# A change to a kernel

A Trainium2 kernel in raw Bass. Each change is traced through the code before it is run; then its result is given, and at the end why.

## The inputs

From the reference program:

~~~python
D_MODEL = 1024
BATCH = 1
SEQ = 256
DEPTH = 1
GRID_W = 64
CTX_LEN = 256
MIX_W = D_MODEL
POOL_W = MIX_W // 2
SSM_W = MIX_W - POOL_W
POOL_WINDOWS = (2, 4, 8, 16)
POOL_GROUPS = len(POOL_WINDOWS)
POOL_GW = POOL_W // POOL_GROUPS
SSM_GROUP = 16
SSM_GROUPS = SSM_W // SSM_GROUP
SSM_STATE = 64
N_EXPERTS = 32
N_EXPERT_GROUPS = 4
EXPERTS_PER_GROUP = N_EXPERTS // N_EXPERT_GROUPS
TOP_K = 2
D_EXPERT = D_MODEL // 2
ROUTE_BLOCK = 128
EPS = 1e-6
DT_MIN = 0.001
DT_MAX = 0.1
N_MOD = 6
kernel_name = "hybrid_pool_s5_moe_prefix_dit"
_drawn_inputs = setup_inputs
def setup_inputs(seed: int = 0) -> dict:
    key = jax.random.key(seed)
    ks = jax.random.split(key, 32)
    nrm = lambda k, shape, s: jax.random.normal(k, shape, jnp.float32) * s
    D = D_MODEL
    G, P, I = SSM_GROUPS, SSM_STATE, SSM_GROUP
    a_im_init = jnp.broadcast_to(math.pi * jnp.arange(P, dtype=jnp.float32), (DEPTH, 2, G, P))
    return {
        "x": nrm(ks[0], (BATCH, SEQ, D), 1.0),
        "c": nrm(ks[1], (BATCH, D), 1.0),
        "ctx": nrm(ks[2], (BATCH, CTX_LEN, D), 1.0),
        "c_ctx": nrm(ks[3], (D,), 1.0),
        "w_mod": nrm(ks[4], (DEPTH, D, N_MOD * D), 0.5 * D ** -0.5),
        "b_mod": nrm(ks[5], (DEPTH, N_MOD * D), 0.02),
        "g_mix": 1.0 + nrm(ks[6], (DEPTH, D), 0.02),
        "g_ffn": 1.0 + nrm(ks[7], (DEPTH, D), 0.02),
        "w_in": nrm(ks[8], (DEPTH, D, MIX_W), D ** -0.5),
        "w_out": nrm(ks[9], (DEPTH, MIX_W, D), MIX_W ** -0.5),
        "w_pool": nrm(ks[10], (DEPTH, POOL_GROUPS, POOL_GW, POOL_GW), POOL_GW ** -0.5),
        "s_pool": 1.0 + nrm(ks[11], (DEPTH, POOL_W), 0.02),
        "ssm_a_re": -0.5 + nrm(ks[12], (DEPTH, 2, G, P), 0.01),
        "ssm_a_im": a_im_init + nrm(ks[13], (DEPTH, 2, G, P), 0.01),
        "ssm_log_dt": jax.random.uniform(ks[14], (DEPTH, 2, G), jnp.float32, math.log(DT_MIN), math.log(DT_MAX)),
        "ssm_b_re": nrm(ks[15], (DEPTH, 2, G, P, I), (2 * I) ** -0.5),
        "ssm_b_im": nrm(ks[16], (DEPTH, 2, G, P, I), (2 * I) ** -0.5),
        "ssm_c_re": nrm(ks[17], (DEPTH, 2, G, I, P), (2 * P) ** -0.5),
        "ssm_c_im": nrm(ks[18], (DEPTH, 2, G, I, P), (2 * P) ** -0.5),
        "ssm_d": nrm(ks[19], (DEPTH, SSM_W), 1.0),
        "w_glu": nrm(ks[20], (DEPTH, SSM_W, SSM_W), SSM_W ** -0.5),
        "b_glu": nrm(ks[21], (DEPTH, SSM_W), 0.02),
        "w_router": nrm(ks[22], (D, N_EXPERTS), D ** -0.5),
        "b_router": nrm(ks[23], (N_EXPERTS,), 0.01),
        "w_gate": nrm(ks[24], (DEPTH, N_EXPERTS, D, D_EXPERT), D ** -0.5),
        "w_up": nrm(ks[25], (DEPTH, N_EXPERTS, D, D_EXPERT), D ** -0.5),
        "w_down": nrm(ks[26], (DEPTH, N_EXPERTS, D_EXPERT, D), D_EXPERT ** -0.5),
        "g_final": 1.0 + nrm(ks[27], (D,), 0.02),
    }
def setup_inputs(seed=0):
    import zlib
    import numpy as np
    out = dict(_drawn_inputs(seed))
    spreads = {}
    factors = {'ctx': 47.864,
     'c_ctx': 29.344,
     'g_mix': 3.061,
     's_pool': 3.651,
     'ssm_a_re': 62.56,
     'ssm_a_im': 19.977,
     'ssm_log_dt': 27.597,
     'ssm_b_re': 24.272,
     'ssm_b_im': 29.68,
     'ssm_c_re': 58.885,
     'ssm_c_im': 23.416,
     'b_glu': 46.817,
     'g_final': 9.646,
     'g_ffn': 4.044}
    for name, (base, spread) in spreads.items():
        noise = np.random.default_rng([zlib.crc32(name.encode()), seed]).standard_normal(out[name].shape)
        drawn = base * np.exp(spread * noise) if base else spread * noise
        out[name] = __import__('jax').numpy.asarray(drawn.astype(out[name].dtype))
    for name, factor in factors.items():
        out[name] = (out[name] * factor).astype(out[name].dtype)
    return out
~~~

## The kernel

This version passes the check below. Parts that the changes do not touch are left out, as marked.

~~~python
from contextlib import ExitStack
import numpy as np
import concourse.bass as bass
from concourse import mybir
ALU = mybir.AluOpType
ACT = mybir.ActivationFunctionType
AX = mybir.AxisListType
F32 = mybir.dt.float32
I32 = mybir.dt.int32
P = 128
GRID = 64
WINDOWS = (2, 4, 8, 16)
L = 8
SG = 16
SLOTS = 32
BIG = 65536.0
HUGE = 1e30
EPS = 1e-6
MAGIC = 12582912.0
TWO_PI = 6.283185307179586
PI_A = 6.28125
PI_B = float(np.float32(int((TWO_PI - PI_A) * 2 ** 21) / 2 ** 21))
PI_C = float(np.float32(TWO_PI - PI_A - PI_B))
C_ID, C_UP, C_ONE, C_IOTA, C_STACK, C_COLS = 0, 128, 256, 384, 512, 544
V_C, V_CC, V_GM, V_GF, V_SP, V_D, V_BG, V_B2, V_A = 0, 8, 16, 24, 32, 36, 40, 44, 52
V_COLS = V_A + 3 * 32
def shape_constants():
    k = np.zeros((P, C_COLS), np.float32)
    k[:, C_ID:C_ID + P] = np.eye(P)
    k[:, C_UP:C_UP + P] = np.triu(np.ones((P, P)), 1)
    k[:, C_ONE:C_ONE + P] = 1.0
    k[:, C_IOTA:C_IOTA + 4 * SLOTS] = np.arange(4 * SLOTS) % SLOTS
    k[:, C_STACK:C_STACK + 32] = np.tile(np.eye(32), (4, 1))
    return k
def pooling_matrices():
    t = np.arange(P)
    m = np.zeros((P, len(WINDOWS), P), np.float32)
    for g, w in enumerate(WINDOWS):
        row, at = t // GRID, t % GRID
        lo, hi = np.maximum(at - w // 2, 0), np.minimum(at + w // 2, GRID)
        inside = (row[:, None] == row[None, :]) & (at[:, None] >= lo[None, :]) & (at[:, None] < hi[None, :])
        m[:, g] = inside / (hi - lo)[None, :].astype(np.float32) - np.eye(P)
    return m.reshape(P, -1)
def hybrid_block(nc, x, ctx, w_mod, columns, ssm_bc, b_mod_rows, w_in, w_out, w_pool, w_glu, w_router, b_router,
                 w_gate, w_up, w_down, g_final, consts, pool_consts, out):
    D = x.shape[2]
    KD = D // P
    T = x.shape[1]
    NT = T // P
    NE = w_router.shape[1]
    NGRP = 4
    EPG = NE // NGRP
    F = w_gate.shape[3]
    FC = F // P
    NC = T // L
    DG = 32
    GP = 16
    with ExitStack() as stack:
        def sb(name, floats, dt=F32):
            return stack.enter_context(nc.sbuf_tensor(name, [P, floats], dt))
        sems = {}
        def S(name):
            if name not in sems:
                sems[name] = stack.enter_context(nc.semaphore(name))
            return sems[name]
        wts = sb("wts", 2 * 12288)
        ra = sb("ra", 8192)
        rc = sb("rc", 8192)
        cb = sb("cb", 4096)
        ut = sb("ut", 2048)
        r2 = sb("r2", 2048)
# ... lines 72 to 79 left out
        small = sb("small", 48)
        pairs = sb("pairs", 2, I32)
        ms, rstd, mhalf = small[:, 0:4], small[:, 4:8], small[:, 8:9]
        ms2, rstd2 = small[:, 12:16], small[:, 16:20]
        ps = stack.enter_context(nc.psum_tensor("ps", [P, 8, 512], F32))
        ident = cst[:, C_ID:C_ID + P]
        upper = cst[:, C_UP:C_UP + P]
        ones = cst[:, C_ONE:C_ONE + P]
        iota = cst[:, C_IOTA:C_IOTA + 4 * SLOTS]
        stack4 = cst[:, C_STACK:C_STACK + NE]
        wm = [wts[:, 0:2048], wts[:, 2048:4096], r2[:, :]]
        wm0 = wm + [wts[:, 20480:22528], wts[:, 22528:24576], ra[:, 4096:6144], ra[:, 6144:8192], wm[0]]
        ST = wts[:, 4096:12288].rearrange("p (d r g m) -> p d r g m", d=2, r=2, g=GP)
        WB = wts[:, 12288:12288 + 8192].rearrange("p (k n) -> p k n", k=KD)
        TT = ra[:, 4096:8192].rearrange("p (t n) -> p t n", t=L)
        E = wts[:, 4096:4608]
        tA, tB = cb[:, 1024:1536], cb[:, 1536:2048]
        tC, tD = ra[:, 3072:3328], ra[:, 3328:3584]
        wpool = wts[:, 7232:7744].rearrange("p (g n) -> p g n", g=4)
        wo_pool = wts[:, 7744:11840].rearrange("p (k n) -> p k n", k=4)
        wo_ssm = wts[:, 12288:16384].rearrange("p (k n) -> p k n", k=4)
        wglu = wts[:, 16384:18432].rearrange("p (k n) -> p k n", k=4)
        cat = wts[:, 18432:20480].rearrange("p (k t) -> p k t", k=KD)
        xc = ra[:, 0:4096].rearrange("p (t d) -> p t d", t=4)
        hT = ra[:, 4096:8192].rearrange("p (k t) -> p k t", k=KD)
        U8 = ra[:, 0:2048].rearrange("p (g q h c) -> p g q h c", g=8, q=4, h=2)
        SS = wts[:, 20480:24576]
        HP = ra[:, 2048:4096].rearrange("p (r g c) -> p r g c", r=2, g=DG)
        SA = rc[:, :].rearrange("p (d r g s j) -> p d r g s j", d=2, r=2, g=GP, s=L)
        MO = rc[:, :].rearrange("p (d r g n) -> p d r g n", d=2, r=2, g=GP)
        Br = cb[:, 0:1024].rearrange("p (d r g j) -> p d r g j", d=2, r=2, g=GP)
        CT = cb[:, 1024:2048].rearrange("p (d r g j) -> p d r g j", d=2, r=2, g=GP)
        BC = cb[:, 0:2048]
        pmat = cb[:, 512:1024].rearrange("p (g t) -> p g t", g=4)
        uP = cb[:, 2048:3072].rearrange("p (t n) -> p t n", t=NT)
        pT = cb[:, 3072:4096].rearrange("p (g t) -> p g t", g=4)
        tmpv = ut[:, 1024:2048].rearrange("p (n w) -> p n w", w=32)
        UTs = ut[:, :].rearrange("p (s q h c) -> p s q h c", s=L, q=4, h=2)
        KS = cb[:, 2048:3072].rearrange("p (d q s j) -> p d q s j", d=2, q=4, s=L)
        KT = ra[:, 2048:3072].rearrange("p (d n) -> p d n", d=2)
        modrow = mr[:, :].rearrange("p (r n) -> p r n", r=3)
        LP = lam[:, :].rearrange("p (k r g) -> p k r g", k=9, r=2)
        PW = pws[:, :].rearrange("p (d r g s) -> p d r g s", d=2, r=2, g=GP)
        silc = sil[:, :].rearrange("p (k m) -> p k m", k=KD)
        MC = mcol[:, :].rearrange("p (v k q) -> p v k q", v=6, k=KD)
        wrt = ut[:, 1024:1024 + KD * NE].rearrange("p (k e) -> p k e", k=KD)
        acc = cb[:, 0:2048]
        ysb = rc[:, 0:1024]
        ysum = rc[:, 1024:2048].rearrange("p (q t c) -> p q t c", q=4, t=L)
        G = rc[:, 2048:3072].rearrange("p (q t c) -> p q t c", q=4, t=L)
        sg = rc[:, 3072:4096].rearrange("p (q t c) -> p q t c", q=4, t=L)
        g1b = cb[:, 3072:4096]
        g2b = ra[:, 6656:7680]
        gfb = r2[:, 0:1024]
# ... lines 134 to 145 left out
        silg = ra[:, 6144:6656].rearrange("p (b f s) -> p b f s", b=2, f=FC)
        oS = cb[:, 0:2048].rearrange("p (n d) -> p n d", n=4)
        PT = cb[:, 2592:2848].rearrange("p (t n) -> p t n", t=NT)
        Pm = cb[:, 2848:3104].rearrange("p (t e s) -> p t e s", t=NT, e=4)
        PG = cb[:, 3104:3360].rearrange("p (t e s) -> p t e s", t=NT, e=4)
        rt = cb[:, 2048:4096]
        NCOL = 4 * NE + 4
        posx = ut[:, 0:NT * NCOL].rearrange("p (t e) -> p t e", t=NT)
        wx = ut[:, 512:512 + NT * NCOL].rearrange("p (t e) -> p t e", t=NT)
        A1 = aux[:, 0:16].rearrange("p (k q) -> p k q", q=2)
        tmp32 = [aux[:, 32 + 32 * n:64 + 32 * n] for n in range(4)]
        pw_re = [cb[:, 128 * k:128 * k + 64] for k in range(4)] + [ra[:, 3584:3648], ra[:, 3712:3776]]
        pw_im = [cb[:, 128 * k + 64:128 * k + 128] for k in range(4)] + [ra[:, 3648:3712], ra[:, 3776:3840]]
        CBv = cb[:, 2048:4096].rearrange("p (d r g m) -> p d r g m", d=2, r=2, g=GP)
        SSv = SS.rearrange("p (n w) -> p n w", w=64)
        (T_ARE, T_AIM, T_LDT, T_DT, T_ADT, T_MAG, T_SIN, T_SHF, T_ANG, T_TH, T_K, T_D1, T_D2, T_T1, T_T2, T_KR,
         T_KI) = range(17)
        def tv(n):
            return vt[:, V_A + 32 * n:V_A + 32 * n + 32] if n <= T_LDT else tmpv[:, n, :]
# ... lines 165 to 182 left out
        u_dram = nc.dram_tensor("u_scratch", [P, 2048], F32).ap()
        block = stack.enter_context(nc.Block())
        def gu_load(eng, b, e, half, which="gate up"):
            at = slice(4 * F * half, 4 * F * half + 4 * F)
            for name, dst, src in (("gate", Wg, w_gate), ("up", Wu, w_up)):
                if name in which:
                    eng.dma_start(dst[b].rearrange("p k f -> p (k f)")[:, at],
                                  src[0, e].rearrange("(p k) f -> p (k f)", k=KD)[:, at]).then_inc(S(f"gu_in{b}{half}"), 16)
        def down_load(eng, four, half, which=range(4)):
            at = slice(2 * D * half, 2 * D * half + 2 * D)
            for j in which:
                eng.dma_start(Wd[j].rearrange("p k d -> p (k d)")[:, at],
                              w_down[0, four(j)].rearrange("(p k) d -> p (k d)", k=FC)[:, at]).then_inc(S(f"down_in{half}"), 16)
        def down_load_one(eng, four, f):
            for j in range(4):
                eng.dma_start(Wd[j][:, f, :], w_down[0, four(j)].rearrange("(p k) d -> p k d", k=FC)[:, f, :]).then_inc(S(f"down_one{f}"), 16)
        def store(eng, t, h):
            eng.dma_start(out[0, t * P:(t + 1) * P, 512 * h:512 * (h + 1)],
                          xn2[:, t, 512 * h:512 * (h + 1)]).then_inc(S("out_done"), 16)
        @block.sync
        def _(sp):
# ... lines 204 to 217 left out
            def mod_chunk(r, k):
                n = r * KD + k
                if n >= 2 * KD + 3:
                    sp.wait_ge(S("mod2_used"), n - 2 * KD - 2)
                else:
                    sp.wait_ge(S("mod_used"), {8: 3, 9: 8, 10: 2}.get(n, n - 2))
                sp.dma_start(wm[n % 3], w_mod[0, k * P:(k + 1) * P, 2048 * r:2048 * (r + 1)]).then_inc(S(f"wmod_in{n % 3}"), 16)
# ... lines 225 to 242 left out
            for t in range(L):
                if t:
                    sp.dma_start(TT[0:SG * t, t, :], KT[SG * (L - 1 - t):SG * (L - 1), 0, :]).then_inc(S("toep_in"), 16)
                sp.dma_start(TT[SG * t:P, t, :], KT[0:SG * (L - t), 1, :]).then_inc(S("toep_in"), 16)
            sp.dma_start(wglu, w_glu[0].rearrange("(k p) n -> p k n", p=P)).then_inc(S("wglu_in"), 16)
            sp.dma_start(wo_ssm, w_out_v[:, 4:8, :]).then_inc(S("wo_ssm_in"), 16)
# ... lines 249 to 272 left out
            def second_two(i):
                for b in range(2):
                    for half in range(2):
                        sp.wait_ge(S("gu_half"), 8 * i + 2 * b + half + 1)
                        gu_load(sp, b, (4 * i + 2 + b) % NE, half)
            def downs(i, half):
                sp.wait_ge(S("down_mm" if half else "down_half"), 4 * i if half else i)
                down_load(sp, lambda j: (4 * i + j) % NE, half)
            def next_two(i):
                for b in range(2):
                    for half in range(2):
                        sp.wait_ge(S("gu_half"), 8 * i + 4 + 2 * b + half + 1)
                        gu_load(sp, b, (4 * i + 4 + b) % NE, half)
# ... lines 286 to 304 left out
        def _(gp):
            gp.memset(cb[:, 2048:4096], 0.0).then_inc(S("cb_zero"), 1)
            gp.wait_ge(S("mhalf_set"), 1)
            for t in range(4):
# ... lines 309 to 314 left out
            for a in range(2):
                for r in range(2):
                    for d in range(2):
                        gp.tensor_scalar(CBv[64 * a:64 * a + 64, d, r, :, 16 * a:16 * a + 16], CT[64 * a:64 * a + 64, d, r],
                                         1.0 if r == 0 else -1.0, None, ALU.mult).then_inc(S("cb_part"), 1)
                        gp.wait_ge(S("cb_part"), 4 * a + 2 * r + d + 1)
            gp.sem_inc(S("cb_ready"), 1)
            gp.wait_ge(S("mod_col"), 1)
            gp.tensor_tensor(A1, MC[:, 1, :, :], vt[:, V_GM:V_GM + 8].unsqueeze(2).broadcast_to([P, KD, 2]),
                             ALU.mult).then_inc(S("a1_ready"), 1)
            steps = [0]
            def step(ins):
                steps[0] += 1
                ins.then_inc(S("pw_step"), 1)
                gp.wait_ge(S("pw_step"), steps[0])
            gp.wait_ge(S("sa_ready"), 2)
            pr, pi = LP[:, 8, 0, :], LP[:, 8, 1, :]
            for k in range(6):
                if k:
# ... lines 334 to 336 left out
                    gp.tensor_tensor(tmp32[1], a_i, m_i, ALU.mult)
                    gp.tensor_tensor(tmp32[2], a_r, m_i, ALU.mult)
                    step(gp.tensor_tensor(tmp32[3], a_i, m_r, ALU.mult))
                    gp.tensor_tensor(tmp32[0], tmp32[0], tmp32[1], ALU.subtract)
                    step(gp.tensor_tensor(tmp32[2], tmp32[2], tmp32[3], ALU.add))
                    pr, pi = tmp32[0], tmp32[2]
                if k == 4:
                    gp.wait_ge(S("x_t"), KD)
                gp.tensor_copy(pw_re[k][:, 0:32], pr)
                gp.tensor_copy(pw_re[k][:, 32:64], pr)
                gp.tensor_scalar(pw_im[k][:, 0:32], pi, -1.0, None, ALU.mult)
                step(gp.tensor_copy(pw_im[k][:, 32:64], pi))
            gp.sem_inc(S("pw_ready"), 1)
            gp.wait_ge(S("sa_ready"), 4)
            gp.dma_start(pmat, pool_consts.rearrange("p (g t) -> p g t", g=4)).then_inc(S("pmat_in"), 16)
            gp.wait_ge(S("pool_mm"), 1)
            gp.dma_start(brb, b_router.rearrange("(a d) -> a d", a=1).broadcast_to([P, NE])).then_inc(S("br_in"), 16)
            gp.wait_ge(S("ysum_ready"), 4)
            gp.dma_start(wrt, w_router.rearrange("(p k) e -> p k e", k=KD)).then_inc(S("wr_in"), 16)
            for t in range(2 * NT):
                if t == NT:
                    gp.wait_ge(S("mod2_used"), KD)
                    gp.dma_start(gfb, g_final.rearrange("(a d) -> a d", a=1).broadcast_to([P, D])).then_inc(S("gf_in"), 16)
                gp.wait_ge(S("ms2_ready"), t + 1)
                gp.tensor_tensor(rstd2[:, t:t + 1], ms2[:, t:t + 1], mhalf, ALU.pow).then_inc(S("rstd2_ready"), 1)
        @block.tensor
        def _(pe):
            def mod_chunk(r, k, bank):
                n = r * KD + k
                if k == 0:
                    pe.wait_ge(S("bmod_in"), 16)
# ... lines 368 to 379 left out
            def mod_turn(r, bank):
                pe.wait_ge(S("modrow"), r + 1)
                for b in range(4):
                    mm = pe.transpose(ps[:, bank, 128 * b:128 * b + 128], modrow[:, r, 128 * b:128 * b + 128], ident)
                mm.then_inc(S("mod_t"), 1)
            def turn_sa(d, r, part):
                pe.wait_ge(S("sa_ready"), 2 * d + r + 1)
                for g4 in part:
                    n = 8 * d + 4 * r + g4
                    if n == 9:
                        pe.wait_ge(S("ks_copy"), 1)
                    elif n >= 2 and n != 8:
                        pe.wait_ge(S("st_copy"), n - 1)
                    for g in range(4):
                        mm = pe.transpose(ps[:, (n + 1) % 2, 128 * g:128 * g + 128],
                                          SA[:, d, r, 4 * g4 + g].rearrange("p s j -> p (s j)"), ident)
                    mm.then_inc(S("sa_t"), 1)
            def turn_x(k):
                if k == 3:
                    pe.wait_ge(S("st_copy"), 7)
                elif k >= 4:
                    pe.wait_ge(S("ht_ready"), 2 * (k - 3))
                for t in range(4):
                    mm = pe.transpose(ps[:, (5, 6, 7, 1)[k % 4], 128 * t:128 * t + 128], xc[:, t, P * k:P * k + P], ident)
                mm.then_inc(S("x_t"), 1)
# ... lines 405 to 419 left out
            def lag_kernels(d):
                pe.wait_ge(S("cb_ready"), 1)
                pe.wait_ge(S("st_copy"), (8, 15)[d])
                for q in range(4):
                    for r in range(2):
                        for g in range(4):
                            mm = pe.matmul(ps[32 * g:32 * g + 32, d, 128 * q:128 * q + 128], CBv[:, d, r, 4 * q + g, :],
                                           SA[:, d, r, 4 * q + g].rearrange("p s j -> p (s j)"),
                                           start=(r == 0), stop=(r == 1), skip_group_check=True)
                mm.then_inc(S("kk_mm"), 1)
            def turn_kernels():
                pe.wait_ge(S("ks_ready"), 1)
                for d in range(2):
                    for q in range(4):
                        mm = pe.transpose(ps[:, d, 128 * q:128 * q + 128], KS[:, d, q].rearrange("p s j -> p (s j)"), ident)
                    mm.then_inc(S("kt_t"), 1)
            def u_ssm(q):
                if q == 3:
                    pe.wait_ge(S("u_ssm_ev"), 1)
                for k in range(KD):
                    if q == 0:
                        pe.wait_ge(S("ht_ready"), 2 * k + 2)
                    mm = pe.matmul(ps[:, 4 + q % 3, :], WB[:, k, 512 + P * q:512 + P * q + P], hT[:, k, :],
                                   start=(k == 0), stop=(k == KD - 1))
                    if q == 0 and k < 4:
                        turn_x(k + 4)
                mm.then_inc(S("u_ssm_mm"), 1)
            def u_pool(t):
                for k in range(KD):
                    mm = pe.matmul(ps[:, t, :], hT[:, k, 256 + P * t:256 + P * t + P], WB[:, k, 0:512],
                                   start=(k == 0), stop=(k == KD - 1))
                mm.then_inc(S("u_pool_mm"), 1)
# ... lines 452 to 502 left out
            for g in range(4):
                mm = pe.matmul(ps[:, g // 2, 256 * (g % 2):256 * (g % 2) + 256], wpool[:, g, :], pT[:, g, :],
                               start=True, stop=True, skip_group_check=True)
            mm.then_inc(S("pool_mm"), 1)
# ... lines 507 to 514 left out
            for g in range(8):
                for q in range(4):
                    grp = 8 * q + g
                    pe.matmul(ps[32 * q:32 * q + 32, 4 + g % 2, 128 * (g // 2):128 * (g // 2) + 128], U8[:, g, q, 1, :],
                              TT[:, :, SG * grp:SG * grp + SG], start=(g < 2), stop=False, skip_group_check=True)
            def spread(v_r, j0, bank):
                for h in range(2):
                    j = j0 + h
                    mm = pe.matmul(ps[:, bank + h, :], ones[32 * j:32 * j + 1, :], modrow[32 * j:32 * j + 1, v_r, :],
                                   start=True, stop=True)
                mm.then_inc(S("spread_mm"), 1)
            pe.wait_ge(S("modrow"), 2)
            pe.wait_ge(S("s_ev"), 8)
            spread(1, 0, 6)
            pe.wait_ge(S("hp_ready"), 1)
            for m in range(4):
                for d in range(2):
                    for r in range(2):
                        for q in range(4):
                            for a in range(2):
                                g = 2 * m + a
                                mm = pe.matmul(ps[32 * q:32 * q + 32, 4 + a, 128 * m:128 * m + 128],
                                               HP[64 * a:64 * a + 64, r, 16 * d + 4 * q + m, :],
                                               MO[64 * a:64 * a + 64, d, r, 4 * q + m, :],
                                               start=False, stop=(d == 1 and r == 1), skip_group_check=True)
            mm.then_inc(S("y_mm"), 1)
            pe.wait_ge(S("g1_ready"), 1)
            spread(1, 2, 6)
            pe.wait_ge(S("ysb_ready"), 1)
            for t in range(L):
                mm = pe.transpose(ps[:, 4 + t // 4, 128 * (t % 4):128 * (t % 4) + 128], ysb[:, P * t:P * t + P], ident)
# ... lines 546 to 577 left out
            def start_outputs(t):
                pe.wait_ge(S("x2_ready"), t + 1)
                for n in (2 * t, 2 * t + 1):
                    mm = pe.matmul(ps[:, n, :], ident, x2[:, t, 512 * (n % 2):512 * (n % 2) + 512], start=True, stop=False,
                                   skip_group_check=True)
                if t == NT - 1:
                    mm.then_inc(S("outs_started"), 1)
# ... lines 585 to 621 left out
            BANKS = (6, 7, 4, 5)
            def gather(r):
                for k in (2 * r, 2 * r + 1):
                    for t in range(NT):
                        o = ps[:, BANKS[r], 256 * (k % 2):256 * (k % 2) + 256].rearrange("p (e t s) -> p t e s", e=4, t=NT)[:, t]
                        mm = pe.matmul(o, h2P[:, t, k, :], Pm[:, t], start=True, stop=True, skip_group_check=True)
                mm.then_inc(S("gather_mm"), 1)
            def scatter(h, stop=False):
                for t in range(NT):
                    mm = pe.matmul(ps[:, 2 * t + h, :], PT[:, t, :], oS[:, 2 * h + t, :], start=False, stop=stop, skip_group_check=True)
                return mm
# ... lines 633 to 657 left out
            def turn_hidden(i, j):
                pe.wait_ge(S("gu_copy"), 4 * i + j + 1)
                if j >= 2:
                    pe.wait_ge(S("hid_ready"), 4 * i + j - 1)
                for f in range(FC):
                    mm = pe.transpose(ps[:, 6 + j % 2, P * f:P * f + P], gu[:, j % 2, P * f:P * f + P], ident)
                mm.then_inc(S("hid_turn"), 1)
            def turn_gates(i):
                pe.wait_ge(S("gates"), i + 1)
                pe.wait_ge(S("gu_copy"), 4 * i + 4)
                for t in range(NT):
                    mm = pe.transpose(ps[:, 5, P * t:P * t + P], PG[:, t].rearrange("p e s -> p (e s)"), ident)
                mm.then_inc(S("pt_turn"), 1)
# ... lines 671 to 720 left out
        def _(act):
# ... lines 722 to 739 left out
            def copy_st(d, r):
                for n in range(8 * d + 4 * r, 8 * d + 4 * r + 4):
                    act.wait_ge(S("sa_t"), n + 1)
                    act.copy(ST[:, d, r, 4 * (n % 4):4 * (n % 4) + 4, :],
                             ps[:, (n + 1) % 2, :].rearrange("p (g m) -> p g m", g=4)).then_inc(S("st_copy"), 1)
            copy_st(0, 0)
            copy_st(0, 1)
            def mod_rows(r, bank):
                act.wait_ge(S("mod_used"), KD * (r + 1))
                act.copy(modrow[:, r, :], ps[:, bank, :]).then_inc(S("modrow"), 1)
            def mod_columns(bank):
                act.wait_ge(S("mod_t"), 1)
                v = ps[:, bank, :].rearrange("p (b j m) -> p j b m", b=4, j=4)
                o = mcol[:, 0:32].rearrange("p (j b q) -> p j b q", j=4, b=4)
                for j in (2, 3):
                    mm = act.activation(o[:, j], v[:, j, :, 0:2], ACT.Identity, bias=ones[:, 0:1])
                mm.then_inc(S("mod_col"), 1)
                for j in (0, 1):
                    mm = act.copy(o[:, j], v[:, j, :, 0:2])
                mm.then_inc(S("mod_col"), 1)
# ... lines 760 to 768 left out
            def u_evacuate(q):
                act.wait_ge(S("u_ssm_mm"), q + 1)
                for h in range(2):
                    mm = act.copy(UTs[:, :, q, h, :], ps[:, 4 + q % 3, 256 * h:256 * h + 256].rearrange("p (c s) -> p s c", s=L))
                mm.then_inc(S("u_ssm_ev"), 1)
                act.wait_ge(S("u_ssm_ev"), q + 1)
                act.dma_start(u_dram.rearrange("p (s q n) -> p s q n", s=L, q=4)[:, :, q],
                              ut[:, :].rearrange("p (s q n) -> p s q n", s=L, q=4)[:, :, q]).then_inc(S(f"u_out{q // 2}"), 16)
# ... lines 777 to 800 left out
            take_states(1)
            def up_copy(t):
                act.wait_ge(S("u_pool_mm"), t + 1)
                act.copy(uP[:, t, :], ps[:, t, :]).then_inc(S("uP_copy"), 1)
            up_copy(0)
            up_copy(1)
            mod_rows(1, 7)
            act.wait_ge(S("window_mm"), 1)
            act.copy(pT, ps[:, 2:4, :].rearrange("p a (g t) -> p (a g) t", g=2)).then_inc(S("pT_copy"), 1)
            act.wait_ge(S("pool_mm"), 1)
            for g in range(4):
                mm = act.activation(cat[:, g, :], ps[:, g // 2, 256 * (g % 2):256 * (g % 2) + 256], ACT.Copy,
                                    scale=vt[:, V_SP + g:V_SP + g + 1])
            mm.then_inc(S("cat_pool"), 1)
            act.wait_ge(S("spread_mm"), 1)
            act.copy(g1b, ps[:, 6:8, :].rearrange("p a n -> p (a n)")).then_inc(S("g1_ready"), 1)
            act.wait_ge(S("y_mm"), 1)
            for a in range(2):
                mm = act.copy(ysb.rearrange("p (t g a i) -> p a g t i", g=4, a=2, t=L)[:, a],
                              ps[:, 4 + a, :].rearrange("p (g t i) -> p g t i", g=4, t=L))
            mm.then_inc(S("ysb_ready"), 1)
            act.wait_ge(S("spread_mm"), 2)
            act.copy(sh2b, ps[:, 6:8, :].rearrange("p a n -> p (a n)")).then_inc(S("sh2_ready"), 1)
            for q in range(4):
                act.wait_ge(S("ysum_ready"), q + 1)
                act.activation(G[:, q], ysum[:, q], ACT.Gelu_apprx_tanh).then_inc(S("gelu"), 1)
            for m in range(4):
                act.wait_ge(S("glu_mm"), m // 2 + 1)
                act.activation(sg[:, m], ps[:, 4 + m // 2, 256 * (m % 2):256 * (m % 2) + 256].rearrange("p (t c) -> p t c", t=L),
                               ACT.Sigmoid, bias=vt[:, V_BG + m:V_BG + m + 1]).then_inc(S("sig_ready"), 1)
            for t in range(NT):
# ... lines 832 to 850 left out
            BANKS = (6, 7, 4, 5)
            def take_gathered(n, r):
                act.wait_ge(S("gather_mm"), n + r + 1)
                act.copy(xm[:, 2 * r:2 * r + 2], ps[:, BANKS[r], :].rearrange("p (k e s) -> p k e s", k=2, e=4)).then_inc(S("xm_ready"), 1)
            def take_gate_up(i, j):
                act.wait_ge(S("gu_half"), 8 * i + 2 * j + 2)
                act.copy(gu[:, j % 2, :].rearrange("p (f q) -> p q f", f=FC),
                         ps[:, 4 + j % 2, :].rearrange("p (q f) -> p q f", f=FC)).then_inc(S("gu_copy"), 1)
            def silu(i, j):
                act.wait_ge(S("hid_turn"), 4 * i + j + 1)
                act.activation(silg[:, j % 2], ps[:, 6 + j % 2, :].rearrange("p (f n) -> p f n", f=FC)[:, :, 0:2 * SLOTS],
                               ACT.Silu).then_inc(S("silg_ready"), 1)
            def four(i):
                take_gate_up(i, 0)
                take_gate_up(i, 1)
                silu(i, 0)
                take_gate_up(i, 2)
                silu(i, 1)
                take_gate_up(i, 3)
                silu(i, 2)
                silu(i, 3)
                act.wait_ge(S("pt_turn"), i + 1)
                act.copy(PT, ps[:, 5, 0:T].rearrange("p (t n) -> p t n", t=NT)).then_inc(S("pt_copy"), 1)
# ... lines 874 to 893 left out
        def _(dve):
            chain = [0]
            def link(ins):
                chain[0] += 1
                ins.then_inc(S("dve_link"), 1)
                dve.wait_ge(S("dve_link"), chain[0])
            def tt(o, a, b, op):
                return dve.tensor_tensor(o, a, b, op)
# ... lines 902 to 948 left out
            for r in range(2):
                dve.tensor_copy(PW[:, 0, r], LPv[:, 0, r, :, 0:L][:, :, ::-1])
                link(dve.tensor_copy(PW[:, 1, r], LPv[:, 1, r, :, 0:L]))
            dve.wait_ge(S("bc_in"), 16)
            for d in range(2):
                kr = tv(T_KR)[:, 16 * d:16 * d + 16].unsqueeze(2).broadcast_to([P, GP, SG])
                ki = tv(T_KI)[:, 16 * d:16 * d + 16].unsqueeze(2).broadcast_to([P, GP, SG])
                br_, bi_ = Br[:, d, 0], Br[:, d, 1]
                t = ps[:, 2, 0:256].rearrange("p (g j) -> p g j", g=GP)
# ... lines 958 to 961 left out
                link(tt(bi_, bi_, kr, ALU.mult))
                tt(br_, br_, t, ALU.subtract)
                link(tt(bi_, bi_, u, ALU.add))
            dve.sem_inc(S("bbar_ready"), 1)
            def powers_times(dst, pw, m, d, sign_im, done):
                    for rr in range(2):
                        for h in range(2):
                            g = slice(8 * h, 8 * h + 8)
                            pr = pw[:, d, 0, g].unsqueeze(3).broadcast_to([P, 8, L, SG])
                            pi = pw[:, d, 1, g].unsqueeze(3).broadcast_to([P, 8, L, SG])
                            mr_ = m[:, d, 0, g].unsqueeze(2).broadcast_to([P, 8, L, SG])
                            mi_ = m[:, d, 1, g].unsqueeze(2).broadcast_to([P, 8, L, SG])
                            o = dst[:, d, rr, g]
                            t = ps[:, 2:4, :].rearrange("p a (g s j) -> p (a g) s j", g=4, s=L)
                            if rr == 0:
                                tt(o, pr, mr_, ALU.mult)
                                link(tt(t, pi, mi_, ALU.mult))
                                ins = tt(o, o, t, ALU.subtract)
                            else:
                                tt(o, pr, mi_, ALU.mult)
                                link(tt(t, pi, mr_, ALU.mult))
                                if sign_im > 0:
                                    ins = tt(o, o, t, ALU.add)
                                else:
                                    ins = dve.scalar_tensor_tensor(o.rearrange("p g s j -> p (g s j)"), o.rearrange("p g s j -> p (g s j)"), -1.0,
                                                                   t.rearrange("p g s j -> p (g s j)"), ALU.mult, ALU.subtract)
                            if h == 0:
                                link(ins)
                        ins.then_inc(S(done), 1)
                        dve.wait_ge(S(done), 2 * d + rr + 1)
            for d in range(2):
                powers_times(SA, PW, Br, d, 1, "sa_ready")
            def take_kernels(d):
                dve.wait_ge(S("kk_mm"), d + 1)
                dve.tensor_copy(KS[:, d].rearrange("p q s j -> p (q s j)"), ps[:, d, :]).then_inc(S("ks_copy"), 1)
            take_kernels(0)
            for r in range(2):
                dve.tensor_copy(PW[:, 0, r], LPv[:, 0, r, :, 1:L + 1])
                link(dve.tensor_copy(PW[:, 1, r], LPv[:, 1, r, :, 1:L + 1][:, :, ::-1]))
            MOv = MO.rearrange("p d r g (s j) -> p d r g s j", s=L)
            dve.wait_ge(S("sa_t"), 8)
            powers_times(MOv, PW, CT, 0, -1, "mo_half")
            take_kernels(1)
            dve.wait_ge(S("ks_copy"), 2)
            tt(KS[:, 1, :, 0, :], KS[:, 1, :, 0, :], KS[:, 0, :, L - 1, :], ALU.add).then_inc(S("ks_ready"), 1)
            dve.wait_ge(S("sa_t"), 16)
            powers_times(MOv, PW, CT, 1, -1, "mo_half")
            dve.wait_ge(S("mo_half"), 4)
            dve.sem_inc(S("mo_ready"), 1)
            dve.wait_ge(S("pw_ready"), 1)
            def half(v, h):
                return v.rearrange("p n (x h g) -> p n x h g", x=4, h=2)[:, :, :, h, :]
            def factor(v, h, n):
                return v.rearrange("p (x h g) -> p x h g", x=4, h=2)[:, :, h, :].unsqueeze(1).broadcast_to([P, n, 4, 8])
            def advance(steps, h):
                views = []
                for prev, cur, k, n, a, b in steps:
                    pv, cv = half(prev, h), half(cur, h)
                    av = a[:, 0:32 * n].rearrange("p (n x g) -> p n x g", n=n, x=4)
                    bv = b[:, 0:32 * n].rearrange("p (n x g) -> p n x g", n=n, x=4)
                    fi = factor(pw_im[k], h, n)
                    for r in range(2):
                        tt(bv[:, :, 2 * r:2 * r + 2], pv[:, :, 2 * (1 - r):2 * (1 - r) + 2], fi[:, :, 2 * r:2 * r + 2], ALU.mult)
# ... lines 1025 to 1034 left out
            for h in range(2):
                dve.wait_ge(S("s_ev"), 4 * h + 4)
                for lv in range(5):
                    n, st = 16 >> lv, 1 << lv
                    steps = [(SSv[:, st - 1:32:2 * st], SSv[:, 2 * st - 1:32:2 * st], (0, 1, 3, 4, 5)[lv], n, tA, tB)]
                    if lv < 3:
                        steps.append((S4[:, lv, 8:16], S4[:, lv + 1, 8:16], 0, 8, tC, tD))
                    advance(steps, h)
            def pair(v):
                return v.rearrange("p n (r g) -> p n r g", r=2)
# ... lines 1045 to 1047 left out
            for n in range(7):
                prev = Ev[:, n]
                tt(tB[:, 0:64].rearrange("p (r g) -> p r g", r=2), prev.rearrange("p (r g) -> p r g", r=2)[:, ::-1, :],
                   pw_im[3].rearrange("p (r g) -> p r g", r=2), ALU.mult)
                link(tt(tA[:, 0:64], prev, pw_re[3], ALU.mult))
                link(tt(tA[:, 0:64], tA[:, 0:64], S4[:, 3, 8 + n], ALU.add))
                link(tt(Ev[:, n + 1], tA[:, 0:64], tB[:, 0:64], ALU.add))
            dve.wait_ge(S("toep_in"), 16 * (2 * L - 1))
            HPd = [HP[:, :, 0:16, :].rearrange("p r g (b k) -> p k b r g", k=4),
                   HP[:, :, 16:32, ::-1].rearrange("p r g (b k) -> p k b r g", k=4)]
            a8, b8 = tA.rearrange("p (n w) -> p n w", w=64), tB.rearrange("p (n w) -> p n w", w=64)
            for k in range(4):
                if k == 0:
# ... lines 1061 to 1063 left out
                for r in range(2):
                    tt(b8[:, :, 32 * r:32 * r + 32], Ev[:, :, 32 * (1 - r):32 * (1 - r) + 32],
                       pw_im[k - 1][:, 32 * r:32 * r + 32].unsqueeze(1).broadcast_to([P, 8, 32]), ALU.mult)
                link(tt(a8, Ev, pw_re[k - 1].unsqueeze(1).broadcast_to([P, 8, 64]), ALU.mult))
                link(tt(a8, a8, S4[:, k - 1, 8:16], ALU.add))
                for d in range(2):
                    ins = tt(HPd[d][:, k], pair(a8)[:, :, :, 16 * d:16 * d + 16], pair(b8)[:, :, :, 16 * d:16 * d + 16], ALU.add)
                if k < 3:
                    link(ins)
            ins.then_inc(S("hp_ready"), 1)
            def mod_sum(k):
                n = 2 * KD + k
                dve.wait_ge(S(f"wmod_in{n % 3}"), 16 * ((n - KD) // 3 + 1))
                w = silc[:, k, 0:1]
                if k == 0:
                    dve.tensor_scalar(acc, wm[n % 3], w, None, ALU.mult).then_inc(S("mod2_used"), 1)
                else:
                    dve.wait_ge(S("mod2_used"), k)
                    dve.scalar_tensor_tensor(acc, wm[n % 3], w, acc, ALU.mult, ALU.add).then_inc(S("mod2_used"), 1)
            dve.wait_ge(S("window_mm"), 1)
            dve.wait_ge(S("hp_ready"), 1)
            for k in range(3):
                mod_sum(k)
            dve.wait_ge(S("y_t"), 1)
            yv = ps[:, 4:6, :].rearrange("p a (t q c) -> p q (a t) c", t=4, q=4)
            for q in range(4):
                dve.scalar_tensor_tensor(ysum[:, q], UTs[:, :, q, 1, :], vt[:, V_D + q:V_D + q + 1], yv[:, q],
                                         ALU.mult, ALU.add).then_inc(S("ysum_ready"), 1)
            for k in range(3, 6):
                mod_sum(k)
            for m in range(4):
                dve.wait_ge(S("sig_ready"), m + 1)
                tt(cat[:, 4 + m, :].rearrange("p (c t) -> p t c", t=L), G[:, m], sg[:, m], ALU.mult).then_inc(S("cat_ssm"), 1)
            for k in range(6, KD):
                mod_sum(k)
            dve.wait_ge(S("g1_ready"), 1)
            def residual(t, at, n):
                tmp = ra[:, 5120 + 1024 * t + at:5120 + 1024 * t + at + n]
                v = ps[:, 2 * t:2 * t + 2, :].rearrange("p a n -> p (a n)")[:, at:at + n]
                link(tt(tmp, v, g1b[:, at:at + n], ALU.mult))
                return tt(x2[:, t, at:at + n], x2[:, t, at:at + n], tmp, ALU.add)
            def norm(t):
                dve.wait_ge(S("ss2_ready"), t + 1)
                dve.tensor_scalar(ms2[:, t:t + 1], ms2[:, t:t + 1], 1.0 / D, EPS, ALU.mult, ALU.add).then_inc(S("ms2_ready"), 1)
                dve.wait_ge(S("rstd2_ready"), t + 1)
                dve.wait_ge(S("a2b_ready"), 1)
                link(dve.scalar_tensor_tensor(hn[:, t, :], x2[:, t, :], rstd2[:, t:t + 1], A2b, ALU.mult, ALU.mult))
                dve.wait_ge(S("sh2_ready"), 1)
                tt(h2P[:, t].rearrange("p k q -> p q k"), hn[:, t, :].rearrange("p (q k) -> p q k", k=KD),
                   sh2b.rearrange("p (q k) -> p q k", k=KD), ALU.add).then_inc(S("h2_rows"), 1)
# ... lines 1114 to 1116 left out
            dve.wait_ge(S("cat_ssm"), 4)
            tt(A2diag.rearrange("p (k q) -> p k q", k=KD), ident.unsqueeze(1).broadcast_to([P, KD, P]),
               A2.unsqueeze(2).broadcast_to([P, KD, P]), ALU.mult).then_inc(S("a2_diag"), 1)
            dve.wait_ge(S("mix_mm"), 2)
            dve.wait_ge(S("xres_in0"), 16)
# ... lines 1122 to 1134 left out
            dve.wait_ge(S("score"), 1)
            link(tt(sel, sc, brb.unsqueeze(1).broadcast_to([P, NT, NE]), ALU.add))
            for t in range(NT):
                for g in range(NGRP):
# ... lines 1139 to 1141 left out
            def first_best(dst, score, rank, n):
                link(dve.tensor_reduce(best, score, AX.X, ALU.max))
                for t in range(NT):
                    ins = dve.scalar_tensor_tensor(dst[:, t], score[:, t], best[:, t:t + 1], rank, ALU.is_equal, ALU.mult)
                link(ins)
                link(dve.tensor_reduce(best, dst, AX.X, ALU.max))
                link(tt(dst, dst, best.unsqueeze(2).broadcast_to([P, NT, n]), ALU.is_equal))
# ... lines 1149 to 1165 left out
            def columns(v, at):
                return v[:, :, at].unsqueeze(3).broadcast_to([P, NT, 4, SLOTS])
# ... lines 1168 to 1170 left out
            dve.wait_ge(S("gate_mm"), 1)
            tt(Pm, iota4, columns(posx, slice(0, 4)), ALU.is_equal).then_inc(S("slots"), 1)
            dve.memset(PT, 0.0)
            link(dve.memset(oS, 0.0))
# ... lines 1175 to 1189 left out
            BANKS = (6, 7, 4, 5)
            def four_slots(i, last):
                tt(PG, iota4, columns(posx, bass.ds(4 * i, 4)), ALU.is_equal).then_inc(S("onehot"), 1)
                if not last:
                    dve.wait_ge(S("gather_mm"), 4 * i + 4)
                    tt(Pm, iota4, columns(posx, bass.ds(4 * i + 4, 4)), ALU.is_equal).then_inc(S("slots"), 1)
                dve.wait_ge(S("onehot"), i + 1)
                tt(PG, PG, columns(wx, bass.ds(4 * i, 4)), ALU.mult).then_inc(S("gates"), 1)
            def four_hidden(i):
                for j in range(4):
                    dve.wait_ge(S("silg_ready"), 4 * i + j + 1)
                    tt(hid[:, j], silg[:, j % 2], ps[:, 6 + j % 2, :].rearrange("p (f n) -> p f n", f=FC)[:, :, 2 * SLOTS:4 * SLOTS],
                       ALU.mult).then_inc(S("hid_ready"), 1)
            def four_out(i):
                for n in range(4):
                    dve.wait_ge(S("down_mm"), 4 * i + n + 1)
                    tt(oS[:, n, :], ps[:, BANKS[n], :], g2b[:, 512 * (n // 2):512 * (n // 2) + 512], ALU.mult).then_inc(S("out_copy"), 1)
# ... lines 1207 to 1224 left out
_AS_THEY_COME = ("x", "ctx", "w_mod", "w_in", "w_out", "w_pool", "w_glu", "w_router", "b_router", "w_gate", "w_up",
                 "w_down", "g_final")
_ORDER = ("x", "ctx", "w_mod", "columns", "ssm_bc", "b_mod_rows", "w_in", "w_out", "w_pool", "w_glu", "w_router",
# ... lines 1228 to 1231 left out
    def by_state(v):
        return v.reshape(2, 16, 2, 64).transpose(2, 3, 0, 1).reshape(P, 32)
# ... lines 1234 to 1246 left out
def kernel(**inputs):
# ... lines 1248 to 1251 left out
    for name, a in lay_out(inputs).items():
        arrays[f"in_{name}"] = a
        args.append(nc.dram_tensor(f"in_{name}", a.shape, mybir.dt.from_np(a.dtype), kind="ExternalInput").ap())
    shape = inputs["x"].shape
    args.append(nc.dram_tensor("out_x", shape, F32, kind="ExternalOutput").ap())
# ... lines 1257 to 1260 left out
~~~

## The check

Each version is built for the chip and then run in the instruction-level simulator with its race detector on. The run must end, and the outputs must be finite and agree with the reference within bounds. A version can fail by a data race, a semaphore race, a deadlock, NaN or inf, wrong values, a read of memory that it has not written, or a refusal by the build. The simulator fills memory that was never written with NaN and refuses most reads of bytes that still belong to an earlier tile. The race detector takes semaphore waits and drains, with what follows from them, as order. Queue order serves between TensorE's matmuls and transposes, except in the row-tile case below; on another engine it does not order a compute instruction's write after an earlier compute instruction's read, whatever the distance. It also counts as data races, when nothing orders them, two engines on one PSUM bank and 32-partition quadrant, reads included; two matmuls from different row tiles of one tiling mode into one bank and quadrant; and two Pool instructions in which different Q7 cores both read or both write the same 16 partitions, the cores being counted from each operand's start partition. A wait on an engine's compute instruction covers its earlier compute instructions. Most reads of SBUF or PSUM bytes last written under another tensor's name are refused, padding included.

## Change 1, to the kernel above

~~~diff
--- before.py
+++ after.py
@@ -92,8 +92,8 @@
         ST = wts[:, 4096:12288].rearrange("p (d r g m) -> p d r g m", d=2, r=2, g=GP)
         WB = wts[:, 12288:12288 + 8192].rearrange("p (k n) -> p k n", k=KD)
         TT = ra[:, 4096:8192].rearrange("p (t n) -> p t n", t=L)
-        E = wts[:, 4096:4608]
-        tA, tB = cb[:, 1024:1536], cb[:, 1536:2048]
+        E = wts[:, 5120:5632]
+        tA, tB = wts[:, 4096:4608], wts[:, 4608:5120]
         tC, tD = ra[:, 3072:3328], ra[:, 3328:3584]
         wpool = wts[:, 7232:7744].rearrange("p (g n) -> p g n", g=4)
         wo_pool = wts[:, 7744:11840].rearrange("p (k n) -> p k n", k=4)
@@ -112,7 +112,7 @@
         BC = cb[:, 0:2048]
         pmat = cb[:, 512:1024].rearrange("p (g t) -> p g t", g=4)
         uP = cb[:, 2048:3072].rearrange("p (t n) -> p t n", t=NT)
-        pT = cb[:, 3072:4096].rearrange("p (g t) -> p g t", g=4)
+        pT = wts[:, 5632:6656].rearrange("p (g t) -> p g t", g=4)
         tmpv = ut[:, 1024:2048].rearrange("p (n w) -> p n w", w=32)
         UTs = ut[:, :].rearrange("p (s q h c) -> p s q h c", s=L, q=4, h=2)
         KS = cb[:, 2048:3072].rearrange("p (d q s j) -> p d q s j", d=2, q=4, s=L)
@@ -349,6 +349,31 @@
             gp.sem_inc(S("pw_ready"), 1)
             gp.wait_ge(S("sa_ready"), 4)
             gp.dma_start(pmat, pool_consts.rearrange("p (g t) -> p g t", g=4)).then_inc(S("pmat_in"), 16)
+            gp.wait_ge(S("mo_powers"), 1)
+            gp.wait_ge(S("sa_t"), 16)
+            gp.wait_ge(S("kk_mm"), 2)
+            MOv = MO.rearrange("p d r g (s j) -> p d r g s j", s=L)
+            t = cb[:, 3072:4096].rearrange("p (g s j) -> p g s j", g=8, s=L)
+            for h in range(2):
+                g = slice(8 * h, 8 * h + 8)
+                pr = PW[:, 1, 0, g].unsqueeze(3).broadcast_to([P, 8, L, SG])
+                pi = PW[:, 1, 1, g].unsqueeze(3).broadcast_to([P, 8, L, SG])
+                cr = CT[:, 1, 0, g].unsqueeze(2).broadcast_to([P, 8, L, SG])
+                ci = CT[:, 1, 1, g].unsqueeze(2).broadcast_to([P, 8, L, SG])
+                gp.tensor_tensor(MOv[:, 1, 0, g], pr, cr, ALU.mult)
+                step(gp.tensor_tensor(t, pi, ci, ALU.mult))
+                step(gp.tensor_tensor(MOv[:, 1, 0, g], MOv[:, 1, 0, g], t, ALU.subtract))
+            step(gp.tensor_scalar(PW[:, 1, 0], PW[:, 1, 0], -1.0, None, ALU.mult))
+            for h in range(2):
+                g = slice(8 * h, 8 * h + 8)
+                pr = PW[:, 1, 0, g].unsqueeze(3).broadcast_to([P, 8, L, SG])
+                pi = PW[:, 1, 1, g].unsqueeze(3).broadcast_to([P, 8, L, SG])
+                cr = CT[:, 1, 0, g].unsqueeze(2).broadcast_to([P, 8, L, SG])
+                ci = CT[:, 1, 1, g].unsqueeze(2).broadcast_to([P, 8, L, SG])
+                gp.tensor_tensor(MOv[:, 1, 1, g], pr, ci, ALU.mult)
+                step(gp.tensor_tensor(t, pi, cr, ALU.mult))
+                step(gp.tensor_tensor(MOv[:, 1, 1, g], MOv[:, 1, 1, g], t, ALU.subtract))
+            gp.sem_inc(S("mo_back"), 1)
             gp.wait_ge(S("pool_mm"), 1)
             gp.dma_start(brb, b_router.rearrange("(a d) -> a d", a=1).broadcast_to([P, NE])).then_inc(S("br_in"), 16)
             gp.wait_ge(S("ysum_ready"), 4)
@@ -527,6 +552,7 @@
             pe.wait_ge(S("s_ev"), 8)
             spread(1, 0, 6)
             pe.wait_ge(S("hp_ready"), 1)
+            pe.wait_ge(S("mo_back"), 1)
             for m in range(4):
                 for d in range(2):
                     for r in range(2):
@@ -813,6 +839,7 @@
                                     scale=vt[:, V_SP + g:V_SP + g + 1])
             mm.then_inc(S("cat_pool"), 1)
             act.wait_ge(S("spread_mm"), 1)
+            act.wait_ge(S("mo_back"), 1)
             act.copy(g1b, ps[:, 6:8, :].rearrange("p a n -> p (a n)")).then_inc(S("g1_ready"), 1)
             act.wait_ge(S("y_mm"), 1)
             for a in range(2):
@@ -998,15 +1025,14 @@
             for r in range(2):
                 dve.tensor_copy(PW[:, 0, r], LPv[:, 0, r, :, 1:L + 1])
                 link(dve.tensor_copy(PW[:, 1, r], LPv[:, 1, r, :, 1:L + 1][:, :, ::-1]))
+            dve.sem_inc(S("mo_powers"), 1)
             MOv = MO.rearrange("p d r g (s j) -> p d r g s j", s=L)
             dve.wait_ge(S("sa_t"), 8)
             powers_times(MOv, PW, CT, 0, -1, "mo_half")
             take_kernels(1)
             dve.wait_ge(S("ks_copy"), 2)
             tt(KS[:, 1, :, 0, :], KS[:, 1, :, 0, :], KS[:, 0, :, L - 1, :], ALU.add).then_inc(S("ks_ready"), 1)
-            dve.wait_ge(S("sa_t"), 16)
-            powers_times(MOv, PW, CT, 1, -1, "mo_half")
-            dve.wait_ge(S("mo_half"), 4)
+            dve.wait_ge(S("mo_half"), 2)
             dve.sem_inc(S("mo_ready"), 1)
             dve.wait_ge(S("pw_ready"), 1)
             def half(v, h):
@@ -1082,6 +1108,7 @@
                     dve.scalar_tensor_tensor(acc, wm[n % 3], w, acc, ALU.mult, ALU.add).then_inc(S("mod2_used"), 1)
             dve.wait_ge(S("window_mm"), 1)
             dve.wait_ge(S("hp_ready"), 1)
+            dve.wait_ge(S("mo_back"), 1)
             for k in range(3):
                 mod_sum(k)
             dve.wait_ge(S("y_t"), 1)
~~~

### Trace

1. The hunks, in order.
- Views: `E` moves from wts 4096:4608 to 5120:5632. `tA`, `tB` move from cb 1024:2048 to wts 4096:5120.
- `pT` moves from cb 3072:4096 to wts 5632:6656.
- Pool gains the backward half of `MO` (rc 4096:8192), with scratch `t` = cb 3072:4096, an in-place negation of `PW[:, 1, 0]`, and waits on `mo_powers` 1, `sa_t` 16 and `kk_mm` 2. It raises `mo_back`.
- PE waits on `mo_back` before the `MO` matmuls.
- ACT waits on `mo_back` before `g1b`.
- DVE raises `mo_powers`, drops `powers_times(..., 1, ...)` and its `sa_t` 16 wait, and waits on `mo_half` 2 instead of 4.
- DVE waits on `mo_back` before `mod_sum`.

2. Arithmetic of the real part. The old code gives `pr*mr - pi*mi`. Pool writes `pr*cr` into `MOv[:, 1, 0, g]`, `pi*ci` into `t`, then subtracts. Trips h=0 and h=1 cover g 0:8 and 8:16. The result is the same.

3. Arithmetic of the imaginary part. The old code with `sign_im` = -1 gives `-(pr*mi) - pi*mr`. Pool negates `PW[:, 1, 0]` once, then forms `(-pr)*ci - pi*cr`. The sign matches. Does anything later want the un-negated powers? In the printed lines, DVE after `mo_powers` reads only `PW[:, 0]`, through `powers_times(MOv, PW, CT, 0, ...)`. The PW layout puts d outermost, so d=0 and d=1 share no bytes.

4. Order inside Pool. The unstepped multiply into `MOv` is followed by a stepped multiply into `t`, and the wait on `pw_step` covers earlier instructions. The subtraction is stepped too, so the next trip's overwrite of `t` follows its read. The negation is stepped on both sides: the preceding subtraction's wait covers all reads of `pr`, and its own wait precedes the new reads. `steps[0]` continues from the power loop, so each target equals the number of increments made. `sem_inc(S("mo_back"))` follows the last stepped wait, so it marks completion.

5. Operand legality. `t` is SBUF, unlike the DVE version's `ps[:, 2:4]`, which matters because the Trainium skill's PSUM page forbids GpSimd any PSUM access. Shapes are [P, 8, 8, 16] on all operands of the `tensor_tensor` calls: 1024 floats, equal to the size of cb 3072:4096. All are F32 and start at partition 0, so each Q7 core keeps to its own 16 partitions. `MOv`, `t`, `g`, `pr` and `pi` are plain Python locals, and the later `for t in range(2 * NT)` rebinds harmlessly.

6. Inputs of the Pool block. `PW[:, 1, r]` is written with `link(...)`, which waits for completion before `mo_powers` rises. CT is DMA-loaded and already read by Pool for `CBv`; that wait lies in omitted lines. Is CT d=1 (cb 1536:2048) overwritten early? The old `tA`/`tB` would have done so, but they moved. `acc` = cb 0:2048 is written by `mod_sum`, now behind DVE's `mo_back`. `pmat` is cb 512:1024 and the first four `pw` entries lie in cb 0:512, both clear of CT.

7. The output, rc 4096:8192, holds SA d=1. Its readers are the transposes (n = 8..15, counted by `sa_t` 16) and `lag_kernels(1)` (`kk_mm` 2). Both are awaited, and DVE's writes of SA d=1 precede those through `sa_ready`. DVE's d=0 products stay in rc 0:4096. They need `sa_t` 8, which is kept, and `kk_mm` 1, covered by `take_kernels(0)`.

8. Scratch cb 3072:4096. Its previous owner is CBv d=1, read until `kk_mm` 2. KS is cb 2048:3072 and `uP` is the same range, so neither touches `t`. `pT` would have collided, but it was moved. `g1b` takes the bytes next, and ACT's added wait on `mo_back` closes that.

9. New `tA`/`tB`: do they run over live ST? ST starts at wts 4096 with 128 floats per g, so wts 4096:5120 is ST[d=0, r=0, g 0..7]. `advance(steps, 0)` starts after `s_ev` 4, when second-half state matmuls may still run. `factor` splits columns as `(x h g)` with h=2 and g=8, so half 0 is g 0..7 in both directions. Its states use ST of g 0..7 and the other half uses g 8..15. The placement fits exactly if the omitted `state_inputs` keeps that split, as the `s_ev` wait of `4 * h + 4` indicates. For n=16 each scratch needs 32*16 = 512 floats, which fits; the later `a8`, `b8` need 8*64 = 512.

10. New `E` at 5120:5632 is ST g 8..11. Its use comes after `advance(steps, 1)`, hence after `s_ev` 8. It meets neither `tB`, which ends at 5120, nor `pT`, which begins at 5632. Ev has 8 entries of 64, so 512 floats is right.

11. New `pT` at 5632:6656 covers ST[0,0,g 12..15] and ST[0,1,g 0..3]. ACT writes it after `take_states(1)` and `window_mm`. The body of `take_states` is left out; since DVE takes `s_ev` 8 as all states evacuated, the state matmuls precede this on ACT's stream. The reader is the pool matmul, and the size is 4*256 = 1024. `wpool` begins at 7232, clear of it. Weight loads that later reuse wts are in omitted lines, as are several views, so their waits cannot be checked here.

12. `mo_half` and `mo_ready`. With d=0 only, `mo_half` receives one increment for each rr: total 2, and the inner waits ask for 1 and 2. The wait for 2 is met. `mo_ready` now rises earlier. DVE's scratch in banks 2 and 3 is finished by then, so a PSUM user gated on it stays safe. The printed MO d=1 consumer has its own `mo_back` wait; MO d=0 is complete before `hp_ready`.

13. Could it deadlock? Pool needs `mo_powers` (DVE after `kk_mm` 1), `sa_t` 16 and `kk_mm` 2. Those depend on `cb_ready`, `st_copy` and `ks_copy`, all produced without anything Pool does after `pw_ready`. `pw_ready` precedes the new block, so DVE's scan proceeds. `mo_back` then needs no event from PE's `MO` loop, from `g1b` or from `mod_sum`. The later `brb` load waits on `pool_mm`, which does not need `mo_back`. No cycle appears.

14. Semaphores: `mo_powers` and `mo_back` each have one increment and waits at 1 only. `pw_step` has one producer and one waiter, so no different increment can satisfy a wait.

15. Weighing: no printed line yields a fault. The riskiest new access is `tA`/`tB` over ST during the second half of the state matmuls, closed by `dve.wait_ge(S("s_ev"), 4 * h + 4)` with the g 0..7 split. The Pool scratch is closed by `kk_mm` 2 and `mo_back`. Residual doubt lies with the hidden views and loads around wts 4096:6656. The forecast is a pass; a data race would be the alternative.

Verdict before the run: it passes the check (chance of passing: 79 in 100).

### Result

The version passed the check. It also gave the right result on a Trainium2 chip.

## Why change 1 passed

A near version failed with a data race:

~~~text
RaceCondition: Single-core race (core 0)
WRITE(cb) without proper synchronization with prior op READ(cb) which is Pool instruction #87, but this WRITE is only synchronized with Pool instructions through #77.
Prior Instruction I-569 :  PL TensorTensor out=[dt.float32@cb_set+3072:[[4096, 128], [1, 1024]]] in=[dt.float32@pws_set+384:[[512, 128], [1, 64], [0, 16]], dt.float32@cb_set+1536:[[4096, 128], [16, 8], [0, 8], [1, 16]]] op=AluOpType.mult  update:S[pw_step]++1
[cut]
~~~

From that version to this one:

~~~diff
--- before.py
+++ after.py
@@ -1109,4 +1109,5 @@
             dve.wait_ge(S("window_mm"), 1)
             dve.wait_ge(S("hp_ready"), 1)
+            dve.wait_ge(S("mo_back"), 1)
             for k in range(3):
                 mod_sum(k)
~~~

The easiest break was lifetime. `CT` for d=1 is cb 1536:2048, which Pool now reads in its own time, while `acc = cb[:, 0:2048]` is overwritten by DVE's `mod_sum`. Previously DVE did the products itself, in `powers_times(MOv, PW, CT, 1, -1, "mo_half")`, and waited on `mo_half` 4 long before `mod_sum`. After the move, DVE's waits on `window_mm` and `hp_ready` do not cover Pool's block; `dve.wait_ge(S("mo_back"), 1)` does, since `mo_back` rises after the last `step`.

The near version lacks exactly that line. Its message names Pool's read: output cb+3072 (`t`), inputs pws+384 (`PW[:, 1, 1]`) and cb+1536 (`CT[:, 1, 0]`). That is the h=0 `step(gp.tensor_tensor(t, pi, cr, ALU.mult))` of the imaginary part. The writer is cut off; it is likely the first `mod_sum`, ordered after Pool only through #77, likely by way of `pw_ready`.

The deciding rule, from the check and the message, is that a write on one engine needs a semaphore path from another engine's earlier read. The Trainium skill's overview agrees that engines run in parallel and order only through semaphores. The scratch in cb 3072:4096 is guarded likewise by `kk_mm` 2 before and ACT's `mo_back` wait before `g1b`.

The trace in hindsight. Step 6 decided it: it set `acc` = cb 0:2048 against CT d=1 and closed the overlap with DVE's `mo_back`, the very line the near version lacks. One slip there: "The old `tA`/`tB` would have done so" is true only of `tB`, cb 1536:2048; `tA`, cb 1024:1536, covers CT d=0. Step 9 rested on the omitted `state_inputs` for the split of groups 0..7 and 8..15, and step 11 on the omitted `take_states` and on unseen loads into wts. The pass settles both doubts for the simulator, and the correct result on the chip supports them there.

To carry over. When part of a computation moves to another engine, list every buffer the moved block still reads, and check that each later writer of those bytes waits on the block's completion; the waits it had on the old engine's progress no longer cover those reads.
